# A change to a kernel

A Trainium2 kernel in raw Bass. Each change is traced through the code before it is run; then its result is given, and at the end why.

## The inputs

From the reference program:

~~~python
D_MODEL = 1024
BATCH = 1
SEQ = 256
DEPTH = 2
CHUNK = 64
Q_BLOCK = 128
HEAD_DIM = 64
A_Q_HEADS = D_MODEL // (2 * HEAD_DIM)
A_KV_HEADS = A_Q_HEADS // 4
WINDOW = 128
WINDOW_CHUNKS = WINDOW // CHUNK
B_HEADS = D_MODEL // (2 * HEAD_DIM)
C_HEADS = D_MODEL // HEAD_DIM
MEM_LEN = 256
MEM_HEADS = 4
MEM_HEAD_DIM = D_MODEL // MEM_HEADS
D_FF = 256 * ((8 * D_MODEL // 3 + 255) // 256)
N_EXPERTS = 8
TOP_K = 2
D_EXPERT = 7 * D_MODEL // 2
N_EVEN = (DEPTH + 1) // 2
N_ODD = DEPTH // 2
ALPHA = (2.0 * DEPTH) ** 0.25
BETA = (8.0 * DEPTH) ** -0.25
LN_EPS = 1e-5
FORGET_BIAS_INIT = 3.0
AB_SPLITS = (A_Q_HEADS * HEAD_DIM, A_KV_HEADS * HEAD_DIM, A_KV_HEADS * HEAD_DIM,
             B_HEADS * HEAD_DIM, B_HEADS * HEAD_DIM, B_HEADS * HEAD_DIM)
AB_IN = sum(AB_SPLITS)
AB_OUT = (A_Q_HEADS + B_HEADS) * HEAD_DIM
C_SPLITS = (C_HEADS * HEAD_DIM, C_HEADS * HEAD_DIM, C_HEADS * HEAD_DIM, C_HEADS)
C_IN = sum(C_SPLITS)
C_OUT = C_HEADS * HEAD_DIM
def setup_inputs(seed: int = 0) -> dict:
    key = jax.random.key(seed)
    ks = jax.random.split(key, 20)
    def nrm(k, shape, scale):
        return jax.random.normal(k, shape, jnp.float32) * scale
    d_inv = D_MODEL ** -0.5
    return {
        "x": nrm(ks[0], (BATCH, SEQ, D_MODEL), 1.0),
        "mem": nrm(ks[1], (BATCH, MEM_LEN, D_MODEL), 1.0),
        "ln_g": 1.0 + nrm(ks[2], (DEPTH, 3, D_MODEL), 0.02),
        "ln_b": nrm(ks[3], (DEPTH, 3, D_MODEL), 0.02),
        "mem_wq": nrm(ks[4], (DEPTH, D_MODEL, D_MODEL), d_inv),
        "mem_wkv": nrm(ks[5], (DEPTH, D_MODEL, 2 * D_MODEL), d_inv),
        "mem_wo": nrm(ks[6], (DEPTH, D_MODEL, D_MODEL), d_inv * BETA),
        "ab_w_in": nrm(ks[7], (N_EVEN, D_MODEL, AB_IN), d_inv),
        "ab_sinks": nrm(ks[8], (N_EVEN, A_Q_HEADS), 1.0),
        "ab_w_out": nrm(ks[9], (N_EVEN, AB_OUT, D_MODEL), AB_OUT ** -0.5 * BETA),
        "c_w_in": nrm(ks[10], (N_ODD, D_MODEL, C_IN), d_inv),
        "c_b_f": FORGET_BIAS_INIT + nrm(ks[11], (N_ODD, C_HEADS), 0.1),
        "c_w_out": nrm(ks[12], (N_ODD, C_OUT, D_MODEL), C_OUT ** -0.5 * BETA),
        "ffn_w_gate": nrm(ks[13], (N_EVEN, D_MODEL, D_FF), d_inv),
        "ffn_w_up": nrm(ks[14], (N_EVEN, D_MODEL, D_FF), d_inv),
        "ffn_w_down": nrm(ks[15], (N_EVEN, D_FF, D_MODEL), D_FF ** -0.5 * BETA),
        "moe_router": nrm(ks[16], (N_ODD, D_MODEL, N_EXPERTS), d_inv),
        "moe_w_gate": nrm(ks[17], (N_ODD, N_EXPERTS, D_MODEL, D_EXPERT), d_inv),
        "moe_w_up": nrm(ks[18], (N_ODD, N_EXPERTS, D_MODEL, D_EXPERT), d_inv),
        "moe_w_down": nrm(ks[19], (N_ODD, N_EXPERTS, D_EXPERT, D_MODEL), D_EXPERT ** -0.5 * BETA),
    }
def setup_inputs(seed=0):
    import zlib
    import numpy as np
    out = dict(_drawn_inputs(seed))
    spreads = {}
    factors = {'ab_sinks': 7.991, 'c_b_f': 44.04}
    for name, (base, spread) in spreads.items():
        noise = np.random.default_rng([zlib.crc32(name.encode()), seed]).standard_normal(out[name].shape)
        drawn = base * np.exp(spread * noise) if base else spread * noise
        out[name] = __import__('jax').numpy.asarray(drawn.astype(out[name].dtype))
    for name, factor in factors.items():
        out[name] = (out[name] * factor).astype(out[name].dtype)
    return out
~~~

## The kernel

This version passes the check below. Parts that the changes do not touch are left out, as marked.

~~~python
import concourse.bass as bass
from concourse import mybir
from contextlib import ExitStack
F32 = mybir.dt.float32
F32R = mybir.dt.float32r
I32 = mybir.dt.int32
U32 = mybir.dt.uint32
ALU = mybir.AluOpType
ACT = mybir.ActivationFunctionType
AX_X = mybir.AxisListType.X
P = 128
BIG = 1e30
LN_EPS = 1e-5
def trunk(nc, x, mem, ln_g, ln_b, mem_wq, mem_wkv, mem_wo, ab_w_in, ab_sinks, ab_w_out,
          c_w_in, c_b_f, c_w_out, ffn_w_gate, ffn_w_up, ffn_w_down,
          moe_router, moe_w_gate, moe_w_up, moe_w_down, out):
    _, SEQ, D = x.shape
    DEPTH = ln_g.shape[0]
    TB = SEQ // P
# ... lines 20 to 24 left out
    CH = D // DH
# ... lines 26 to 28 left out
    NE = moe_router.shape[2]
    DE = moe_w_gate.shape[3]
    W = 512
# ... lines 32 to 35 left out
    TRI = 3 * P
    CK = 4
# ... lines 38 to 77 left out
    EJ = DE // W
    EK = DE // P
# ... lines 80 to 84 left out
    with ExitStack() as ctx:
# ... lines 86 to 105 left out
        X = take("X", [P, TB, D])
# ... lines 107 to 125 left out
        ident = take("ident", [P, P])
# ... lines 127 to 129 left out
        stats = take("stats", [P, TB, 2, 6])
        mean_var = take("mean_var", [P, TB, 2])
        rstd = take("rstd", [P, TB])
        var_eps = take("var_eps", [P, TB])
        newton = take("newton", [P, TB])
# ... lines 135 to 151 left out
        gb = at("gb", [P, 2, D], F32, o_v)
# ... lines 153 to 174 left out
        pickT = at("pickT", [P, TB * P], F32, o_region + 8 * EK * P + 4 * D)
# ... lines 176 to 180 left out
        pick = at("pick", [P, TB, P], F32, o_scr + 8 * W)
# ... lines 182 to 210 left out
        fin, is_fin, w_fin, last_job = (small[n] for n in ("fin", "is_fin", "w_fin", "last"))
# ... lines 212 to 217 left out
        def sem(name):
            if name not in sems:
                sems[name] = ctx.enter_context(nc.semaphore(name))
            return sems[name]
# ... lines 222 to 227 left out
        filled = [sem(f"filled{i}") for i in range(8)]
# ... lines 229 to 243 left out
        C_INDEX, C_TURN, C_COMBINE = 4, 4 * EJ + 4, 4 * EJ + EK // CK + 2
        def claim(eng, key, b, job=None, signal=True, wait=True):
            if claims[b] and wait:
                eng.wait_ge(emptied[b], claims[b] + (0 if job is None else JOB_CLAIMS[b] * job))
            claims[b] += 1
            signals[b] += signal
            fillings[key] = (b, claims[b], signals[b])
            return bank[b]
        def wait_filled(eng, key, job=None):
            b, _, n = fillings[key]
            eng.wait_ge(filled[b], n + (0 if job is None else JOB_SIGNALS[b] * job))
            return bank[b]
        def wait_emptied(eng, key, job=None):
            b, n, _ = fillings[key]
            eng.wait_ge(emptied[b], n + (0 if job is None else JOB_CLAIMS[b] * job))
        def bank_of(key):
            return bank[fillings[key][0]]
        def empties(ins, key):
            ins.then_inc(emptied[fillings[key][0]], 1)
# ... lines 263 to 295 left out
        def _(pe):
# ... lines 297 to 317 left out
            def product(name, lhs_hi, lhs_lo, between=None, ready=None, split_end=False):
                c0, sizes, cols = blocks[name]
# ... lines 320 to 324 left out
                last = len(sizes) - 1
# ... lines 326 to 339 left out
            def transposes(key, src, tiles, b0, ready=None):
                dst = [claim(pe, f"{key}.{q // 2}", b0 + q // 2) for q in range(0, tiles, 2)]
                for t in range(TB):
                    for k in range(tiles):
# ... lines 344 to 349 left out
                        if t == TB - 1 and (k % 2 or k == tiles - 1):
                            m.then_inc(filled[b0 + k // 2], 1)
            def narrow(name, w_h, w_l, n, ready, staged, sb):
# ... lines 353 to 361 left out
                m.then_inc(filled[4], 1)
# ... lines 363 to 367 left out
                m.then_inc(filled[5], 1)
            pe.wait_ge(sem("ident_made"), 1)
            for _ in range(8):
                nc.tensor.matmul(bank[7][:, 0:P], ident[:, :], ident[:, :], start=True, stop=True,
                                 skip_group_check=True)
# ... lines 373 to 377 left out
            for _ in range(8):
                nc.tensor.matmul(bank[7][:, 0:P], ident[:, :], ident[:, :], start=True, stop=True,
                                 skip_group_check=True)
# ... lines 381 to 385 left out
            for l in range(2):
# ... lines 387 to 397 left out
                for i, name in enumerate(names):
# ... lines 399 to 404 left out
                    if l == 1 and i == 0:
# ... lines 406 to 414 left out
                        m.then_inc(filled[4], 1)
# ... lines 416 to 420 left out
                def scores(p, l=l, us=us):
                    pair_of = (2 * p, 2 * p + 1)
                    d = [claim(pe, f"{l}s{i}", S_BANK[i]) for i in pair_of]
                    for cut in range(2):
                        for i in pair_of:
# ... lines 426 to 431 left out
                            else:
                                nc.tensor.matmul(d[i % 2][:, P:TRI], qT[:, P:SEQ], kT, start=True,
                                                 stop=True, skip_group_check=True)\
                                    .then_inc(filled[S_BANK[i]], 1)
                def second(i, l=l, us=us):
# ... lines 437 to 440 left out
                    for q in range(3):
                        m = nc.tensor.transpose(d[:, q * P:(q + 1) * P], src[:, q * P:(q + 1) * P],
                                                ident[:, :])
                    m.then_inc(filled[b], 1)
                def values(p, l=l, us=us):
# ... lines 446 to 452 left out
                    d = claim(pe, f"{l}o{p}", 7)
                    for kt in range(2):
                        for i in pair_of:
                            vcol, rows = us[i][4], slice(DH * (i % 2), DH * (i % 2) + DH)
                            v = V[:, kt, vcol:vcol + DH]
                            if kt == 0:
                                nc.tensor.matmul(d[rows, 0:SEQ], v, PT_t[i % 2][:, 0:SEQ], start=True,
                                                 stop=True, skip_group_check=True)
                            else:
                                m = nc.tensor.matmul(d[rows, P:SEQ], v, PT_t[i % 2][:, SEQ:TRI],
                                                     start=False, stop=True, skip_group_check=True)
                    m.then_inc(filled[7], 1)
# ... lines 465 to 468 left out
                def mem_kv(i, l=l, fill_outs=fill_outs, kv_pair=kv_pair):
                    for s, blk, k in KV_PIECES[l]:
# ... lines 471 to 473 left out
                        if k == 0:
                            p = (kv_pair + blk) % 2
                            fill_outs[blk] = [(t, claim(pe, f"{name}.{t}", 2 * p + t, signal=False))
# ... lines 477 to 500 left out
                def normed_T(key, n):
                    transposes(key, X, KT, 4, ready=[(sem("normed"), NORMED * n + 2 * (t + 1)) for t in range(TB)])
                def normed_T_beside(key, n, name):
                    p = pair[0] % 2
                    pair[0] += 1
                    outs = [(t, claim(pe, f"{name}.{t}", 2 * p + t, signal=False)) for t in range(TB)]
# ... lines 507 to 521 left out
                def m_scores(h, b, l=l):
                    wait_emptied(pe, f"{l}mq{h // 2}T.{h % 2}")
                    d = claim(pe, f"{l}ms{h}", b)
# ... lines 525 to 529 left out
                    m.then_inc(filled[b], 1)
                def m_turn(i, b, l=l):
                    pe.wait_ge(sem(f"m_ready{l}"), i + 1)
                    d = claim(pe, f"{l}mt{i}", b)
                    for mb in range(2):
                        for t in range(TB):
                            m = nc.tensor.transpose(
                                d[:, mb * SEQ + t * P:mb * SEQ + (t + 1) * P],
                                P_t[i % 2][:, t * SEQ + mb * P:t * SEQ + (mb + 1) * P], ident[:, :])
                    m.then_inc(filled[b], 1)
                def m_values(i, b, l=l):
                    wait_emptied(pe, f"{l}mt{i}")
                    d = claim(pe, f"{l}moT.{i}", b)
# ... lines 543 to 548 left out
                    m.then_inc(filled[b], 1)
                def begin(name):
                    p = pair[0] % 2
                    pair[0] += 1
                    return [(t, claim(pe, f"{name}.{t}", 2 * p + t, signal=False)) for t in range(TB)]
# ... lines 554 to 612 left out
            d = claim(pe, "places", 4)
            nc.tensor.matmul(d[:, 0:NE], tri_lt[:, :], taken[:, 0, :], start=True, stop=True,
                             skip_group_check=True)
            nc.tensor.matmul(d[:, NE:2 * NE], ones[:, :], taken[:, 0, :], start=True, stop=False,
                             skip_group_check=True)
            nc.tensor.matmul(d[:, NE:2 * NE], tri_lt[:, :], taken[:, 1, :], start=False, stop=True,
                             skip_group_check=True)
            for t in range(TB):
                m = nc.tensor.matmul(d[:, 2 * NE:3 * NE], ones[:, :], taken[:, t, :], start=(t == 0),
                                     stop=(t == 1), skip_group_check=True)
            m.then_inc(filled[4], 1)
            def pick_rows(tag):
                for half in range(2):
                    d = claim(pe, f"{tag}{half}", half)
                    for q in range(4):
                        k = 4 * half + q
                        for t in range(TB):
                            m = nc.tensor.matmul(d[:, q * P:(q + 1) * P], X[:, t, k * P:(k + 1) * P],
                                                 pick[:, t, :], start=(t == 0), stop=(t == 1),
                                                 skip_group_check=True)
                    m.then_inc(filled[half], 1)
            def index(tag, job):
                d = claim(pe, tag, 5, job)
                for t in range(TB):
                    m = nc.tensor.matmul(d[:, 0:1], pick[:, t, :], token_no[:, t:t + 1],
                                         start=(t == 0), stop=(t == 1), skip_group_check=True)
                m.then_inc(filled[5], 1)
            def turn(tag, job):
                for half in range(2):
                    d = claim(pe, f"{tag}{half}", half, job)
                    for q in range(4):
                        k = 4 * half + q
                        m = nc.tensor.transpose(d[:, q * P:(q + 1) * P], x_got[:, k * P:(k + 1) * P],
                                                ident[:, :])
                    m.then_inc(filled[half], 1)
            pe.wait_ge(sem("picked"), 1)
            pick_rows("xA")
            pe.wait_ge(sem("rounds_made"), 2)
# ... lines 651 to 662 stand in the diff
                for c in range(EC):
# ... lines 664 to 678 stand in the diff
                        if q % 2 == 0:
                            claim(pe, key, b, job, signal=False)
                        chunk_product(c, [(0, bank[b])], xe_hi, xe_lo, 4 * (q % 2), q % 2 == 0,
                                      q % 2 == 1, W, idx=idx, slot=E_SLOT[c], done=chunk_used)
                    else:
                        i, q = divmod(c - 4 * EJ, EK // CK)
                        if q == 0:
                            claim(pe, f"{z}ed{i}", 4 + i, job, signal=False)
# ... lines 687 to 691 left out
                    if c % 4 == 1 and 1 <= c // 4 <= EJ:
# ... lines 693 to 695 left out
                        d = claim(pe, f"{z}et{j}", b, job)
                        for q in range(4):
                            m = nc.tensor.transpose(d[:, q * P:(q + 1) * P],
                                                    e_h[j % 2][:, q * P:(q + 1) * P], ident[:, :])
                        m.then_inc(filled[b], 1)
                    if c == C_TURN and not z:
# ... lines 702 to 707 left out
            with pe.Fori(0, last) as job:
# ... lines 709 to 712 left out
            expert(last, "z")
        @block.sync
        def _(sp):
            for half in range(2):
                col = slice(half * W, (half + 1) * W)
                sp.dma_start(X[:, :, col], x[0][:, col].rearrange("(t p) d -> p t d", p=P))\
                  .then_inc(sem(f"x_in{half}"), 16)
            for c, (src, n, cols) in enumerate(chunks):
                if c == NSPL:
                    sp.dma_start(mem_tok[:, :, :], mem[0].rearrange("(t p) d -> p t d", p=P))\
                      .then_inc(sem("mem_in"), 16)
                if c >= NRAW:
                    sp.wait_ge(lo_made, c - NRAW + 1)
                dst = raw[c % NRAW][:, 0:n * cols].rearrange("p (k c) -> p k c", k=n)
                sp.dma_start(dst, src).then_inc(raw_in[c % NRAW], 16)
            def expert_chunks(e, job, first=False):
                for c in range(EC):
                    if first and c < NRAW:
                        sp.wait_ge(lo_made, N0 + c - NRAW + 1)
                    elif first and c == NRAW:
                        wait_filled(sp, "router0")
                    else:
                        sp.wait_ge(lo_made, N0 + c - NEXP + 1 + EC * job)
# ... lines 736 to 745 left out
                    sp.dma_start(raw_exp[s][:, :].rearrange("p (k c) -> p k c", k=CK), src)\
                      .then_inc(exp_in[s], 16)
            expert_chunks(0, 0, first=True)
            with sp.Fori(1, NE) as e:
                expert_chunks(e, e)
            sp.wait_ge(sem("rounds_made"), 1)
            n_rounds = sp.value_load(rounds[0:1, 0:1], min_val=1, max_val=2)
            with sp.If(n_rounds > 1):
                with sp.Fori(0, NE) as e:
# ... lines 755 to 765 stand in the diff
                return nc.gpsimd.affine_select(out=dst, in_=dst, pattern=[[step, width]],
                                               compare_op=op, fill=fill, base=base,
                                               channel_multiplier=cm)
            chain = [0]
            def link(ins):
                chain[0] += 1
                ins.then_inc(sem("pool_chain"), 1)
                pool.wait_ge(sem("pool_chain"), chain[0])
            link(nc.gpsimd.memset(ident[:, :], 0.0))
            mask(ident[:, :], P, 0, -1, 1, 1.0, ALU.not_equal).then_inc(sem("ident_made"), 1)
# ... lines 776 to 797 left out
            def ln_params(n):
# ... lines 799 to 803 left out
                pool.dma_start(gb[:, 0, :], ln_g[l, i].partition_broadcast(P)).then_inc(sem("ln_in"), 16)
                pool.dma_start(gb[:, 1, :], ln_b[l, i].partition_broadcast(P)).then_inc(sem("ln_in"), 16)
# ... lines 806 to 809 left out
            for i in range(AH):
                if i >= 2:
                    wait_emptied(pool, f"0s{i - 2}")
                nc.gpsimd.tensor_scalar(a_add[i % 2][:, :], dist[:, :], -(2.0 ** (-8.0 * (i + 1) / AH)) / SC,
                                        None, ALU.mult).then_inc(sem("a_add_made"), 1)
            def split(c):
# ... lines 816 to 818 left out
                nc.gpsimd.tensor_tensor(w_lo[c % NSPL][:, 0:n], raw[c % NRAW][:, 0:n],
                                        w_hi[c % NSPL][:, 0:n].bitcast(F32), ALU.subtract)\
# ... lines 821 to 842 left out
            for i in range(CH):
                pool.wait_ge(sem(f"gate_in{i % 3}"), 16 * (i // 3 + 1))
                for k in (0, SEQ):
                    ins = mask(c_add[i % 3][:, k:k + P], P, 0, -1, 1, -BIG)
                    ins.then_inc(sem("gate_masked"), 1)
# ... lines 848 to 861 left out
            for t in range(TB):
                pool.wait_ge(sem("normed"), NORMED * 4 + 2 * (t + 1))
                pool.dma_start(x_rows[t * P:(t + 1) * P, :], X[:, t, :]).then_inc(sem("x_kept"), 16)
# ... lines 865 to 870 left out
            def get_y(g):
                if g:
                    pool.wait_ge(sem("y_added"), g)
# ... lines 874 to 883 left out
            last = pool.value_load(last_job[0:1, 0:1], min_val=NE - 1, max_val=2 * NE - 1)
            with pool.Fori(0, last) as job:
                pool.wait_ge(sem("index_made"), job + 1)
                pool.sem_inc(sem("x_asked"), 1)
                get_x()
            for half in range(2):
                pool.wait_ge(sem(f"y_kept{half}"), 16 * last + 16)
                pool.sem_inc(sem("y_asked"), 1)
# ... lines 892 to 897 stand in the diff
            unused = [0]
            def copy(dst, src):
                return nc.scalar.activation(dst, src, ACT.Copy)
            def split(upto):
                while cursor[0] <= min(upto, N0 + NSPL):
                    c = cursor[0]
                    cursor[0] += 1
                    if c >= N0:
# ... lines 906 to 922 left out
            def start_rstd(n):
                preload(ACT.Sqrt)
                for t in range(TB):
                    act.wait_ge(sem("var_made"), 2 * n + t + 1)
                    nc.scalar.activation(rstd[:, t:t + 1], rstd[:, t:t + 1], ACT.Sqrt)\
# ... lines 928 to 933 left out
            def mv_evacuate(name, blk):
                wait_block(act, name)
                empties(copy(MV[:, 0, (blk - 2) * W:(blk - 1) * W], bank_of(f"{name}.0")[:, :]),
# ... lines 937 to 940 left out
            for l in range(2):
# ... lines 942 to 954 left out
                for i, name in enumerate(names):
# ... lines 956 to 960 left out
                    src = bank_of(key)
# ... lines 962 to 1009 left out
                def mem_evacuate(i, l=l):
                    if i in KV_DONE[l]:
# ... lines 1012 to 1015 left out
                        else:
# ... lines 1017 to 1020 left out
                            empties(copy(m_stage[:, 0, :], bank_of(f"{name}.0")[:, :]), f"{name}.0")
# ... lines 1022 to 1054 left out
                def mq_stage(i, l=l):
                    name = f"{l}mq{i}"
                    after(name)
                    empties(copy(stage[:, i, 0, :], bank_of(f"{name}.0")[:, :]), f"{name}.0")
                def m_first(h, l=l):
# ... lines 1060 to 1062 left out
                    b = bank_of(f"{l}ms{h}")
# ... lines 1064 to 1100 left out
                if l == 0:
# ... lines 1102 to 1107 left out
                    for j, (_, n) in enumerate(FB):
# ... lines 1109 to 1112 left out
                        for t in range(TB):
                            if j:
                                wait_emptied(act, f"0u{j - 1}.{t}")
                            nc.scalar.activation(act_g[:, t, 0:n], bank_of(f"0g{j}.{t}")[:, 0:n],
# ... lines 1117 to 1139 left out
            last = act.value_load(last_job[0:1, 0:1], min_val=NE - 1, max_val=2 * NE - 1)
            assert cursor[0] == N0 + NSPL + 1
            def expert(job, z):
                nc.scalar.preload_act_table_set("silu_and_others")
                for c in range(EC):
# ... lines 1145 to 1151 left out
                    if c < 4 * EJ and c % 4 == 1:
# ... lines 1153 to 1156 left out
                        nc.scalar.activation(e_g[j % 2][:, :], bank_of(f"{z}eg{j}")[:, :], ACT.Silu)\
                            .then_inc(emptied[fillings[f"{z}eg{j}"][0]], 1)
                    if c == 4 * EJ + EK // CK - 1 or c == EC - 1:
# ... lines 1160 to 1162 left out
                        copy(y[:, i * W:(i + 1) * W], bank_of(f"{z}ed{i}")[:, :])\
                            .then_inc(sem(f"y_made{i}"), 1)
                        act.wait_ge(sem(f"y_made{i}"), job + 1)
# ... lines 1166 to 1172 left out
                    if c % 4 == 2 and 1 <= c // 4 <= EJ:
                        j = c // 4 - 1
                        b = wait_filled(act, f"{z}et{j}", job)
                        copy(eT_hi[:, 4 * j:4 * j + 4, :].rearrange("p k s -> p (k s)"), b[:, :])\
                            .then_inc(sem("eT_hi_made"), 1)
                    if c == C_TURN and not z:
                        turned("xB", job)
            with act.Fori(0, last) as job:
# ... lines 1181 to 1188 stand in the diff
            chain = [0]
            t_hi = [0]
            tt = nc.vector.tensor_tensor
            def link(ins):
                chain[0] += 1
                ins.then_inc(sem("dve_chain"), 1)
                dve.wait_ge(sem("dve_chain"), chain[0])
            def copy(dst, src):
                return nc.vector.tensor_copy(dst, src)
            def split(upto):
                while cursor[0] <= min(upto, N0 + NSPL):
# ... lines 1200 to 1208 left out
                    tt(w_lo[s][:, 0:n], raw[c % NRAW][:, 0:n],
                       w_hi[s][:, 0:n].bitcast(F32), ALU.subtract).then_inc(lo_made, 1)
            def rest(dst, b, hi, key):
                t_hi[0] += 1
                dve.wait_ge(sem("t_hi"), t_hi[0])
                empties(tt(dst, b[:, :], hi.bitcast(F32), ALU.subtract), key)
            def split_to(key, hi, lo, tiles=range(4)):
                for q in tiles:
                    flat = "p k t -> p (k t)"
                    rest(lo[:, 2 * q:2 * q + 2, :].rearrange(flat), bank_of(f"{key}.{q}"),
# ... lines 1219 to 1222 left out
            def add_residual(name, half, t):
                key = f"{name}.{t}"
                xs = X[:, t, half * W:(half + 1) * W]
                empties(nc.vector.scalar_tensor_tensor(out=xs, in0=xs, scalar=ALPHA,
                                                       in1=bank_of(key)[:, :], op0=ALU.mult,
                                                       op1=ALU.add), key)
                wait_emptied(dve, key)
                link(nc.vector.bn_stats(stats[:, t, half, :], xs))
            def norm(n, t):
                xt, r, w = X[:, t, :], rstd[:, t:t + 1], newton[:, t:t + 1]
                v = var_eps[:, t:t + 1]
                link(nc.vector.bn_aggr(mean_var[:, t, :],
                                       stats[:, t, :, :].rearrange("p a b -> p (a b)")))
                link(nc.vector.tensor_scalar(v, mean_var[:, t, 1:2], LN_EPS, None, ALU.add))
                nc.vector.reciprocal(r, v).then_inc(sem("var_made"), 1)
                dve.wait_ge(sem("ln_in"), 32 * (n + 1))
                link(nc.vector.scalar_tensor_tensor(out=xt, in0=xt, scalar=mean_var[:, t, 0:1],
                                                    in1=gb[:, 0, :], op0=ALU.subtract, op1=ALU.mult))
                dve.wait_ge(sem("rstd_made"), 2 * n + t + 1)
                link(nc.vector.tensor_scalar(w, r, r, v, ALU.mult, ALU.mult))
                link(nc.vector.tensor_scalar(w, w, -0.5, 1.5, ALU.mult, ALU.add))
                link(tt(r, r, w, ALU.mult))
                for half in range(2):
                    c = slice(half * W, (half + 1) * W)
                    nc.vector.scalar_tensor_tensor(out=xt[:, c], in0=xt[:, c], scalar=r,
                                                   in1=gb[:, 1, c], op0=ALU.mult, op1=ALU.add)\
# ... lines 1249 to 1266 left out
            def mv_evacuate(name, blk):
                wait_block(dve, name)
                empties(copy(MV[:, 1, (blk - 2) * W:(blk - 1) * W], bank_of(f"{name}.1")[:, :]),
# ... lines 1270 to 1276 left out
            nc.vector.scalar_tensor_tensor(out=dist[:, :], in0=dist[:, :], scalar=-1.0, in1=dist[:, :],
                                           op0=ALU.mult, op1=ALU.max)\
                .then_inc(sem("dist_abs"), 1)
            dve.wait_ge(sem("sink_in"), 16)
            link(nc.vector.tensor_scalar(neg_sinks[:, :], sinks[:, :], -1.0, None, ALU.mult))
            for l in range(2):
                names = [n for n, *_ in QKV[l]]
                if l == 1:
# ... lines 1285 to 1287 left out
                    for t in range(TB):
                        ins = tt(softp[:, t, :], b[:, t * CH:(t + 1) * CH], gate_b[:, :], ALU.add)
                        if t == 0:
                            link(ins)
                    empties(ins, "f")
                    wait_emptied(dve, "f")
                    link(nc.vector.tensor_scalar(softp[:, :, :], softp[:, :, :], -1.0, None, ALU.mult))
# ... lines 1295 to 1297 left out
                    link(tt(softp[:, :, :], softp[:, :, :], softp_t[:, :, :], ALU.max))
                    nc.vector.tensor_scalar(softp[:, :, :], softp[:, :, :], 1.0 / SC, None, ALU.mult)\
# ... lines 1300 to 1307 left out
                for i, name in enumerate(names):
# ... lines 1309 to 1313 left out
                    src = bank_of(key)
# ... lines 1315 to 1340 left out
                def first(i, l=l, us=us):
# ... lines 1342 to 1344 left out
                    if kind == "B":
                        if i < AH + 2:
                            dve.wait_ge(sem(f"probs_made{l}"), 2 * (i - 1))
                        ins = tt(S[:, 0:TRI], b[:, 0:TRI], b_add[:, :], ALU.add)
                        ins.then_inc(sem("z_made"), 1)
# ... lines 1350 to 1362 left out
                    for t, (a, z) in enumerate(((0, P), (P, TRI))):
                        ins = nc.vector.tensor_tensor_reduce(
                            S[:, a:z], b[:, a:z], added[:, a:z], 1.0, -BIG, ALU.add, ALU.max,
                            row_max[:, i % 2, t:t + 1])
                    empties(ins, key)
                    wait_emptied(dve, key)
                    if kind == "A":
                        nc.vector.tensor_scalar(neg_max[:, i % 2, :], row_max[:, i % 2, :], -SC,
                                                neg_sinks[:, h:h + 1], ALU.mult, ALU.min)\
                            .then_inc(sem(f"max_made{l}"), 1)
                    else:
                        nc.vector.tensor_scalar(neg_max[:, i % 2, :], row_max[:, i % 2, :], -SC, None,
                                                ALU.mult).then_inc(sem(f"max_made{l}"), 1)
                def first_end(i, l=l, us=us):
                    S, Pb = S_t[i % 2], P_t[i % 2]
                    if us[i][0] != "B":
# ... lines 1379 to 1381 left out
                        if us[i][0] == "A":
                            dve.wait_ge(sem("sink_made"), i + 1)
                            link(tt(inv, total, sink_exp[:, g, :, n], ALU.add))
                            total = inv
                        link(nc.vector.reciprocal(inv, total))
                        nc.vector.tensor_scalar(Pb[:, 0:P], Pb[:, 0:P], row_inv[:, 0, n:n + 1], None,
                                                ALU.mult)
                        nc.vector.tensor_scalar(Pb[:, P:TRI], Pb[:, P:TRI], row_inv[:, 1, n:n + 1], None,
                                                ALU.mult).then_inc(sem(f"p_ready{l}"), 1)
                        return
                    dve.wait_ge(sem("rest_made"), i - AH + 1)
                    for a, b in ((P, TRI), (0, P)):
                        back = slice(b - 1, a - 1 if a else None, -1)
                        ins = nc.vector.tensor_tensor_scan(
                            S[:, back], S[:, back], ones[:, 0:1].broadcast_to([P, b - a]), 1.0,
                            ALU.mult, ALU.mult)
                        if a:
                            link(ins)
                    link(ins)
                    tt(Pb[:, 0:TRI - 1], Pb[:, 0:TRI - 1], S[:, 1:TRI], ALU.mult)\
# ... lines 1402 to 1404 left out
                def mem_evacuate(i, l=l):
                    if i in KV_DONE[l]:
# ... lines 1407 to 1410 left out
                        else:
# ... lines 1412 to 1415 left out
                            empties(copy(m_stage[:, 1, :], bank_of(f"{name}.1")[:, :]), f"{name}.1")
# ... lines 1417 to 1445 left out
                def mq_stage(i, l=l):
                    name = f"{l}mq{i}"
                    after(name)
                    empties(copy(stage[:, i, 1, :], bank_of(f"{name}.1")[:, :]), f"{name}.1")
                def m_max(h, l=l):
# ... lines 1451 to 1456 left out
                    nc.vector.tensor_scalar(neg_max[:, h % 2, :], row_max[:, h % 2, :], -MSC, None,
                                            ALU.mult).then_inc(sem(f"m_max_made{l}"), 1)
                def m_norm(h, l=l):
                    dve.wait_ge(sem(f"m_probs_made{l}"), 2 * (h + 1))
                    link(nc.vector.reciprocal(row_inv[:, :, h], row_sum[:, 0, :, h]))
                    for t in range(TB):
                        p = P_t[h % 2][:, t * SEQ:(t + 1) * SEQ]
                        ins = nc.vector.tensor_scalar(p, p, row_inv[:, t, h:h + 1], None, ALU.mult)
                    ins.then_inc(sem(f"m_ready{l}"), 1)
# ... lines 1466 to 1482 left out
                if l == 1:
                    dve.wait_ge(sem("r_hi"), 1)
                    tt(r_lo[:, :, :], r_w[:, :, :], r_hi[:, :, :].bitcast(F32), ALU.subtract)\
# ... lines 1486 to 1490 left out
                if l == 0:
                    def h_lo(j):
                        for q in range(FB[j][1] // (2 * P)):
                            k = 4 * j + 2 * q
                            flat = "p k t -> p (k t)"
                            rest(hT_lo[:, k:k + 2, :].rearrange(flat), bank_of(f"0h{j}T.{q}"),
                                 hT_hi[:, k:k + 2, :].rearrange(flat), f"0h{j}T.{q}")
                    for j, (_, n) in enumerate(FB):
# ... lines 1499 to 1503 left out
                        for t in range(TB):
# ... lines 1505 to 1508 left out
                            empties(tt(h_tok[j % 2][:, t, 0:n], bank_of(f"0u{j}.{t}")[:, 0:n],
                                       act_g[:, t, 0:n], ALU.mult), f"0u{j}.{t}")
# ... lines 1511 to 1513 left out
                    tt(f_lo[:, :, :], f_w[:, :, :], f_hi[:, :, :].bitcast(F32), ALU.subtract)\
# ... lines 1515 to 1529 left out
            link(nc.vector.tensor_scalar(best_f[:, :, :], best_i[:, :, :], 1.0, None, ALU.add))
            expert = slot_no[:, 0:NE].unsqueeze(1).broadcast_to([P, TB, NE])
            tt(hot1[:, :, :], expert, best_f[:, :, 0:1].broadcast_to([P, TB, NE]), ALU.is_equal)
            link(tt(hot2[:, :, :], expert, best_f[:, :, 1:2].broadcast_to([P, TB, NE]), ALU.is_equal))
            tt(taken[:, :, :], hot1[:, :, :], hot2[:, :, :], ALU.add).then_inc(sem("taken_made"), 1)
            tt(gap[:, :], best[:, :, 1], best[:, :, 0], ALU.subtract).then_inc(sem("gap_made"), 1)
            link(nc.vector.memset(place[:, :, :], 0.0))
            b = wait_filled(dve, "places")
            link(nc.vector.scalar_tensor_tensor(
                out=place[:, :, 0:NE], in0=b[:, 0:2 * NE].rearrange("p (t e) -> p t e", t=TB), scalar=1.0,
                in1=taken[:, :, :], op0=ALU.add, op1=ALU.mult))
            def picks(nxt):
                for t in range(TB):
                    ins = nc.vector.tensor_scalar(pick[:, t, :], slot_no[:, :], place[:, t, nxt], None,
                                                  ALU.is_equal)
                ins.then_inc(sem("picked"), 1)
# ... lines 1546 to 1548 left out
            def turned(tag, job):
                for half in range(2):
# ... lines 1551 to 1554 left out
                    empties(tt(xe_lo[:, 4 * half:4 * half + 4, :].rearrange(flat), b[:, :],
                               hi.bitcast(F32), ALU.subtract), f"{tag}{half}")
            dve.wait_ge(sem("tokens_made"), 1)
            picks(slice(0, 1))
            nc.vector.tensor_scalar(place[:, :, NE:2 * NE], place[:, :, 0:NE], -float(P), None, ALU.add)
            link(nc.vector.tensor_reduce(most[:, :], bank_of("places")[:, 2 * NE:3 * NE], AX_X, ALU.max))
            nc.vector.nop().then_inc(emptied[4], 1)
            link(nc.vector.tensor_scalar(most[:, :], most[:, :], float(P), 1.0, ALU.is_gt, ALU.add))
            copy(rounds[:, :], most[:, :]).then_inc(sem("rounds_made"), 1)
            nc.vector.tensor_scalar(last_job[:, :], most[:, :], float(NE), -1.0, ALU.mult, ALU.add)\
# ... lines 1565 to 1569 left out
            last = dve.value_load(last_job[0:1, 0:1], min_val=NE - 1, max_val=2 * NE - 1)
            def row_numbers():
                tt(mine[:, 0, :, :], hot1[:, :, :], place[:, :, 0:NE], ALU.mult)
                link(tt(mine[:, 1, :, :], hot2[:, :, :], place[:, :, 0:NE], ALU.mult))
                link(nc.vector.tensor_reduce(nth[:, :, :], mine[:, :, :, :], AX_X, ALU.add))
                link(nc.vector.tensor_scalar(late[:, :, :], nth[:, :, :], float(P), float((NE - 1) * P),
                                             ALU.is_gt, ALU.mult))
                link(tt(nth[:, :, :], nth[:, :, :], late[:, :, :], ALU.add))
                for i in range(2):
                    for t in range(TB):
                        ins = nc.vector.tensor_scalar(late[:, i, t:t + 1], best_f[:, t, i:i + 1], float(P),
                                                      -float(P + 1), ALU.mult, ALU.add)
                link(ins)
                link(tt(nth[:, :, :], nth[:, :, :], late[:, :, :], ALU.add))
                dve.wait_ge(sem("rounds_made"), 2)
                link(nc.vector.tensor_scalar(fin[:, :], most[:, :], float(NE * P), -float(P), ALU.mult, ALU.add))
                link(nc.vector.tensor_scalar(is_fin[:, :, :], nth[:, :, :], fin[:, 0:1], None, ALU.is_ge))
                link(tt(late[:, :, :], nth[:, :, :], is_fin[:, :, :], ALU.mult))
                link(tt(nth[:, :, :], nth[:, :, :], late[:, :, :], ALU.subtract))
                for i in range(2):
                    for t in range(TB):
                        ins = copy(row_i[t][i][:, :], nth[:, i, t:t + 1])
                ins.then_inc(sem("rows_made"), 1)
            def gate_weights():
                dve.wait_ge(sem("gap_exp"), 1)
                link(nc.vector.tensor_scalar(g1[:, :], gap[:, :], 1.0, None, ALU.add))
                link(nc.vector.reciprocal(g1[:, :], g1[:, :]))
                link(tt(g2[:, :], g1[:, :], gap[:, :], ALU.mult))
                for i, g in enumerate((g1, g2)):
                    ins = tt(w_fin[:, i, :], g[:, :], is_fin[:, i, :], ALU.mult)
                link(ins)
# ... lines 1601 to 1606 stand in the diff
                xs, n = X[:, t, half * W:(half + 1) * W], TB * half + t
                for i, g in enumerate((g1, g2)):
                    dve.wait_ge(sem(f"y_got{i}"), 16 * (n + 1))
                    link(nc.vector.scalar_tensor_tensor(
# ... lines 1611 to 1624 stand in the diff
                    idx = N0 + c + EC * job
                    if c < 4 * EJ and c % 4 == 3:
                        j = c // 4
                        dve.wait_ge(chunk_used, idx + 1)
                        wait_emptied(dve, f"{z}eg{j}", job)
                        if j >= 2:
                            wait_filled(dve, f"{z}et{j - 2}", job)
                        ins = tt(e_h[j % 2][:, :], bank_of(f"{z}eu{j}")[:, :], e_g[j % 2][:, :], ALU.mult)
                        ins.then_inc(sem("e_hidden"), 1)
                        dve.wait_ge(sem("e_hidden"), EJ * job + j + 1)
                        nc.vector.nop().then_inc(emptied[fillings[f"{z}eu{j}"][0]], 1)
                    def w_split(n, job=job):
                        r, s = n % NEXP, E_SLOT[n % EC]
                        dve.wait_ge(hi_made, N0 + n + 1 + EC * job)
                        tt(w_lo[s][:, :], raw_exp[r][:, :], w_hi[s][:, :].bitcast(F32),
                           ALU.subtract).then_inc(lo_made, 1)
                    for n in E_SPLIT[c]:
                        if n < EC or not z:
                            w_split(n)
                    if c % 4 == 2 and 1 <= c // 4 <= EJ:
                        j = c // 4 - 1
                        dve.wait_ge(sem("eT_hi_made"), EJ * job + j + 1)
                        empties(tt(eT_lo[:, 4 * j:4 * j + 4, :].rearrange("p k s -> p (k s)"),
                                   bank_of(f"{z}et{j}")[:, :],
                                   eT_hi[:, 4 * j:4 * j + 4, :].rearrange("p k s -> p (k s)").bitcast(F32),
# ... lines 1650 to 1656 stand in the diff
                        nc.vector.nop().then_inc(emptied[fillings["pT"][0]], 1)
                    if c == C_INDEX + 1 and not z:
                        indexed("iB", job)
                        dve.wait_ge(sem("index_made"), job + 1)
                        nc.vector.nop().then_inc(emptied[fillings["iB"][0]], 1)
                    if c == C_TURN and not z:
                        turned("xB", job)
                    if z and c == 2:
                        row_numbers()
                    if z and c == 6:
                        gate_weights()
# ... lines 1668 to 1701 stand in the diff
def kernel(**inputs):
    import numpy as _np
    import concourse.bacc as _bacc
    from concourse import mybir as _mybir
    from concourse.bass_utils import run_bass_kernel_spmd as _run
    nc = _bacc.Bacc("TRN2", target_bir_lowering=False, num_devices=1)
    arrays, args = {}, []
    for name in _INS:
# ... lines 1710 to 1718 left out
~~~

## The check

Each version is built for the chip and then run in the instruction-level simulator with its race detector on. The run must end, and the outputs must be finite and agree with the reference within bounds. A version can fail by a data race, a semaphore race, a deadlock, NaN or inf, wrong values, a read of memory that it has not written, or a refusal by the build. The simulator fills memory that was never written with NaN and refuses most reads of bytes that still belong to an earlier tile.

## Change 1, to the kernel above

~~~diff
--- before.py
+++ after.py
@@ -651,12 +651,16 @@
             last = pe.value_load(last_job[0:1, 0:1], min_val=NE - 1, max_val=2 * NE - 1)
             before = [list(claims), list(signals)]
             def combine(half, job):
+                d = [claim(pe, f"c{half}{t}", 2 * half + t, job) for t in range(TB)]
+                if half:
+                    pe.wait_ge(sem("y_added"), 2 * TB)
+                    for t in range(TB):
+                        nc.tensor.matmul(d[t][:, :], ident[:, :], X[:, t, W:2 * W], start=True, stop=False,
+                                         skip_group_check=True)
+                pe.wait_ge(sem(f"y_made{half}"), job + 1)
                 for t in range(TB):
-                    d = claim(pe, f"c{half}{t}", 2 * half + t, job)
-                    if t == 0:
-                        pe.wait_ge(sem(f"y_made{half}"), job + 1)
-                    nc.tensor.matmul(d[:, :], pickT[:, t * P:(t + 1) * P], y[:, half * W:(half + 1) * W],
-                                     start=True, stop=True, skip_group_check=True)\
+                    nc.tensor.matmul(d[t][:, :], pickT[:, t * P:(t + 1) * P], y[:, half * W:(half + 1) * W],
+                                     start=(half == 0), stop=True, skip_group_check=True)\
                         .then_inc(filled[2 * half + t], 1)
             def expert(job, z):
                 start = list(claims)
@@ -664,15 +668,15 @@
                     idx = N0 + c + EC * job
                     if c < 2:
                         pe.wait_ge(emptied[c], start[c] + JOB_CLAIMS[c] * job)
-                    if c == C_INDEX:
+                    if c == C_INDEX and not z:
                         pe.wait_ge(sem("picked"), job + 2)
-                        if z:
-                            d = claim(pe, "pT", 5, job)
-                            for t in range(TB):
-                                m = nc.tensor.transpose(d[:, t * P:(t + 1) * P], pick[:, t, :], ident[:, :])
-                            m.then_inc(filled[5], 1)
-                        else:
-                            index("iB", job)
+                        index("iB", job)
+                    if c == C_TURN and z:
+                        pe.wait_ge(sem("pick_scaled"), 1)
+                        d = claim(pe, "pT", 5, job)
+                        for t in range(TB):
+                            m = nc.tensor.transpose(d[:, t * P:(t + 1) * P], pick[:, t, :], ident[:, :])
+                        m.then_inc(filled[5], 1)
                     if c < 4 * EJ:
                         j, q = c // 4, c % 4
                         key, b = (f"{z}eg{j}", j % 2) if q < 2 else (f"{z}eu{j}", 2 + j % 2)
@@ -755,11 +759,13 @@
                     expert_chunks(e, e + NE)
             with sp.Else():
                 sp.nop()
+            out_rows = out[0].rearrange("(t p) d -> p t d", p=P)
             for t in range(TB):
-                sp.wait_ge(sem("out_made"), t + 1)
-                sp.dma_start(out[0].rearrange("(t p) d -> p t d", p=P)[:, t, :], X[:, t, :])\
-                  .then_inc(sem("out_done"), 16)
-            sp.wait_ge(sem("out_done"), 16 * TB)
+                sp.wait_ge(sem("upper_made"), t + 1)
+                sp.dma_start(out_rows[:, t, W:2 * W], X[:, t, W:2 * W]).then_inc(sem("out_done"), 16)
+                sp.wait_ge(sem("lower_made"), t + 1)
+                sp.dma_start(out_rows[:, t, 0:W], X[:, t, 0:W]).then_inc(sem("out_done"), 16)
+            sp.wait_ge(sem("out_done"), 2 * 16 * TB)
         @block.gpsimd
         def _(pool):
             def mask(dst, width, base, step, cm, fill, op=ALU.is_ge):
@@ -892,6 +898,14 @@
             pool.wait_ge(sem("rows_made"), 1)
             for g in range(2 * TB):
                 get_y(g)
+            for t in range(TB):
+                xs = X[:, t, 0:W]
+                pool.wait_ge(sem("means_made"), t + 1)
+                link(nc.gpsimd.scalar_tensor_tensor(out=xs, in0=xs, scalar=mean_var[:, t, 0:1],
+                                                    in1=gb[:, 0, 0:W], op0=ALU.subtract, op1=ALU.mult))
+                pool.wait_ge(sem("rstds_refined"), t + 1)
+                nc.gpsimd.scalar_tensor_tensor(out=xs, in0=xs, scalar=rstd[:, t:t + 1], in1=gb[:, 1, 0:W],
+                                               op0=ALU.mult, op1=ALU.add).then_inc(sem("lower_made"), 1)
         @block.scalar
         def _(act):
             cursor = [0]
@@ -1181,8 +1195,10 @@
                 expert(job, "")
             expert(last, "z")
             preload(ACT.Sqrt)
-            act.wait_ge(sem("vars_made"), 1)
-            nc.scalar.activation(rstd[:, :], rstd[:, :], ACT.Sqrt).then_inc(sem("rstds_made"), 1)
+            for t in range(TB):
+                act.wait_ge(sem("vars_made"), t + 1)
+                nc.scalar.activation(rstd[:, t:t + 1], rstd[:, t:t + 1], ACT.Sqrt)\
+                    .then_inc(sem("rstds_made"), 1)
         @block.vector
         def _(dve):
             cursor = [0]
@@ -1601,6 +1617,10 @@
                 for i, g in enumerate((g1, g2)):
                     tt(g[:, :], g[:, :], w_fin[:, i, :], ALU.subtract)
                 link(tt(w_fin[:, 2, :], w_fin[:, 0, :], w_fin[:, 1, :], ALU.add))
+                for t in range(TB):
+                    ins = nc.vector.tensor_scalar(pick[:, t, :], pick[:, t, :], w_fin[:, 2, t:t + 1], None,
+                                                  ALU.mult)
+                ins.then_inc(sem("pick_scaled"), 1)
                 dve.wait_ge(sem("x_kept"), 16 * TB)
                 link(nc.vector.tensor_scalar(X[:, :, :], X[:, :, :], ALPHA, None, ALU.mult))
             def add_got(half, t):
@@ -1611,14 +1631,12 @@
                         out=xs, in0=y_got[i][:, :], scalar=g[:, t:t + 1], in1=xs,
                         op0=ALU.mult, op1=ALU.add))
                 nc.vector.nop().then_inc(sem("y_added"), 1)
-            def add_last(half, job):
+            def add_last(job):
                 for t in range(TB):
-                    xs = X[:, t, half * W:(half + 1) * W]
-                    b = wait_filled(dve, f"c{half}{t}", job)
-                    link(nc.vector.scalar_tensor_tensor(
-                        out=xs, in0=b[:, :], scalar=w_fin[:, 2, t:t + 1], in1=xs,
-                        op0=ALU.mult, op1=ALU.add))
-                    ins = nc.vector.bn_stats(stats[:, t, half, :], xs)
+                    xs = X[:, t, 0:W]
+                    b = wait_filled(dve, f"c0{t}", job)
+                    link(tt(xs, b[:, :], xs, ALU.add))
+                    ins = nc.vector.bn_stats(stats[:, t, 0, :], xs)
                 link(ins)
             def expert(job, z):
                 for c in range(EC):
@@ -1650,7 +1668,7 @@
                                    ALU.subtract), f"{z}et{j}")
                     if c == 0:
                         picks(bass.ds(job, 1) if z else bass.ds(job + 1, 1))
-                    if c == C_INDEX + 1 and z:
+                    if c == C_TURN + 1 and z:
                         b = wait_filled(dve, "pT", job)
                         link(copy(pickT[:, :], b[:, 0:TB * P]))
                         nc.vector.nop().then_inc(sem("pickT_made"), 1)
@@ -1668,34 +1686,36 @@
                     if z and c in C_GOT:
                         add_got(*C_GOT[c])
                     if z and c == C_COMBINE + 1:
-                        add_last(0, job)
+                        add_last(job)
             with dve.Fori(0, last) as job:
                 expert(job, "")
             expert(last, "z")
-            add_last(1, last)
-            for t in range(TB):
-                ins = nc.vector.bn_aggr(mean_var[:, t, :],
-                                        stats[:, t, :, :].rearrange("p a b -> p (a b)"))
-            link(ins)
-            link(nc.vector.tensor_scalar(var_eps[:, :], mean_var[:, :, 1], LN_EPS, None, ALU.add))
-            nc.vector.reciprocal(rstd[:, :], var_eps[:, :]).then_inc(sem("vars_made"), 1)
             dve.wait_ge(sem("ln_in"), 32 * 6)
-            def centre(t):
-                return nc.vector.scalar_tensor_tensor(
-                    out=X[:, t, :], in0=X[:, t, :], scalar=mean_var[:, t, 0:1], in1=gb[:, 0, :],
-                    op0=ALU.subtract, op1=ALU.mult)
-            centre(0)
-            dve.wait_ge(sem("rstds_made"), 1)
-            link(tt(newton[:, :], rstd[:, :], rstd[:, :], ALU.mult))
-            link(tt(newton[:, :], newton[:, :], var_eps[:, :], ALU.mult))
-            link(nc.vector.tensor_scalar(newton[:, :], newton[:, :], -0.5, 1.5, ALU.mult, ALU.add))
-            link(tt(rstd[:, :], rstd[:, :], newton[:, :], ALU.mult))
-            for t in range(TB):
-                if t:
-                    link(centre(t))
-                nc.vector.scalar_tensor_tensor(out=X[:, t, :], in0=X[:, t, :], scalar=rstd[:, t:t + 1],
-                                               in1=gb[:, 1, :], op0=ALU.mult, op1=ALU.add)\
-                    .then_inc(sem("out_made"), 1)
+            def variance(t):
+                b = wait_filled(dve, f"c1{t}", last)
+                link(nc.vector.bn_stats(stats[:, t, 1, :], b[:, :]))
+                nc.vector.bn_aggr(mean_var[:, t, :], stats[:, t, :, :].rearrange("p a b -> p (a b)"))\
+                    .then_inc(sem("means_made"), 1)
+                dve.wait_ge(sem("means_made"), t + 1)
+                v = var_eps[:, t:t + 1]
+                link(nc.vector.tensor_scalar(v, mean_var[:, t, 1:2], LN_EPS, None, ALU.add))
+                nc.vector.reciprocal(rstd[:, t:t + 1], v).then_inc(sem("vars_made"), 1)
+            def upper_half(t):
+                xs, r, w = X[:, t, W:2 * W], rstd[:, t:t + 1], newton[:, t:t + 1]
+                link(nc.vector.scalar_tensor_tensor(
+                    out=xs, in0=bank_of(f"c1{t}")[:, :], scalar=mean_var[:, t, 0:1], in1=gb[:, 0, W:2 * W],
+                    op0=ALU.subtract, op1=ALU.mult))
+                dve.wait_ge(sem("rstds_made"), t + 1)
+                link(nc.vector.tensor_scalar(w, r, r, var_eps[:, t:t + 1], ALU.mult, ALU.mult))
+                link(nc.vector.tensor_scalar(w, w, -0.5, 1.5, ALU.mult, ALU.add))
+                tt(r, r, w, ALU.mult).then_inc(sem("rstds_refined"), 1)
+                dve.wait_ge(sem("rstds_refined"), t + 1)
+                nc.vector.scalar_tensor_tensor(out=xs, in0=xs, scalar=r, in1=gb[:, 1, W:2 * W],
+                                               op0=ALU.mult, op1=ALU.add).then_inc(sem("upper_made"), 1)
+            variance(0)
+            upper_half(0)
+            variance(1)
+            upper_half(1)
 _INS = ["x", "mem", "ln_g", "ln_b", "mem_wq", "mem_wkv", "mem_wo", "ab_w_in", "ab_sinks", "ab_w_out",
         "c_w_in", "c_b_f", "c_w_out", "ffn_w_gate", "ffn_w_up", "ffn_w_down",
         "moe_router", "moe_w_gate", "moe_w_up", "moe_w_down"]
~~~

### Trace

1. Hunks in order.
 - PE `combine`: both claims move to the front. Half 1 gains identity matmuls of `X[:, t, W:2W]` into banks 2 and 3, and the `pickT` matmuls of half 1 use `start=False`.
 - PE `expert`: the `pT` transpose moves from c = `C_INDEX` to c = `C_TURN`, still bank 5. It waits `pick_scaled` in place of `picked`.
 - sync: four output DMAs behind `upper_made` and `lower_made`; the final `out_done` wait is 64.
 - gpsimd: the lower half of the last norm, two ops per t.
 - scalar: Sqrt per column, waits `vars_made` t + 1.
 - vector: `pick` scaled in `gate_weights`; `add_last` handles only half 0, without the weight; the pT copy moves to `C_TURN + 1`; the tail is rewritten as `variance` and `upper_half`.

2. Constants: DE = 3584, so EJ = 7, EK = 28, EK // CK = 7. Down chunks follow 28 gate/up chunks; two halves of 7 give c = 28..41, so EC = 42 by the printed divmod. `C_INDEX` = 4, `C_TURN` = 32, `C_COMBINE` = 37.

3. Can the later `pT` collide in bank 5? `ed0` is claimed in bank 4 at c = 28 and `ed1` in bank 5 at c = 28 + 7 = 35. `pT` at c = 32 precedes `ed1`, as it did at c = 4. The per-bank claim order seen in print is therefore unchanged. DVE reads the bank at c = 33, links the copy, then its nop raises `emptied[5]`, for which the `ed1` claim waits. The bank of `et` is in a left-out line, but `et` ran beside `ed0` already and its last transpose is at c = 29. Bank 5 closes on `emptied[fillings["pT"][0]]`.

4. Does `pick_scaled` come in time, and does the scaled `pick` hold the right value? `gate_weights` runs on DVE at z, c = 6. The PE reaches c = 32 later in its stream, and nothing DVE needs up to c = 6 comes from a later PE step. `pick` was written at c = 0 by `picks`, without a link; `row_numbers` at c = 2 then has many links, each a wait on a later DVE instruction, and DVE is a strict FIFO. `link(tt(w_fin[:, 2, :], ...))` orders the weight before its use as a pointer scalar. Only the second scaling carries the increment; it completes behind the first in that FIFO. In z, printed code no longer reads `pick` unscaled: `index` is guarded by `not z`.

5. Algebra: `pick[token, t, slot]` times `w_fin[token, 2, t]`, transposed, gives `pickT[slot, token]` times that token's weight. The matmul then yields weight times y, matching the removed `scalar=w_fin[:, 2, t:t + 1]`. `add_last` with a plain ADD is thus equivalent. `pick` now lives to c = 32 at `o_scr + 8*W`; whether another buffer shares those bytes is in left-out lines, so no finding rests on it. `pickT` is written later than before and read at the same place, so its live interval only shrinks.

6. Does the PE wait for `pickT` before `combine(0)`? The wait on `pickT_made` stands in left-out lines. The increment now comes from DVE c = 33, and `combine(0)` must precede DVE's `add_last` at c = 38; a wait next to the combine is satisfiable. Nothing printed contradicts it.

7. Could `combine(1)` deadlock on `y_added` >= 4? It is followed by a wait for `y_made1`, which ACT raises at c = EC - 1 = 41, so it can only finish after the PE's down products. `add_got` raises `y_added` once for each of (half, t), four in total, needing `y_got` from the pool. The pool waits `y_kept` of jobs before the last and `y_added` g for g = 1..3. Neither needs `combine(1)`. The chain is y_got 0, y_added 1, …, y_added 4, without a loop.

8. Is X upper final when the identity matmul reads it? `link(... X ... ALPHA)` at c = 6, then each `add_got` links its STTs before the nop increment. At y_added = 4, both columns of both halves are done. `add_last` afterwards touches only columns 0:W, disjoint from W:2W.

9. Accumulation in banks 2 and 3: t = 0 identity starts bank 2, t = 1 identity starts bank 3, then `pickT` products with `start=(half == 0)` = False add. The Trainium skill's PSUM page says a first matmul clears the bits of its whole 2 KiB bank on the written quadrants; the two groups occupy separate banks, so neither clears the other. Each output is 512 fp32, one bank. `ident` and X are F32 in SBUF. Prior contents were `eu` products, guarded by the claims.

10. DVE tail, t = 0. `wait_filled(c10)` comes after the third matmul of `combine(1)`; PE matmuls complete in program order (TensorE page), so both identity reads of X have finished before `upper_half` overwrites X. While DVE reads bank 2, the PE may write bank 3: no collision. `bn_stats` is linked; `stats[:, 0, 0, :]` was covered by `link(ins)` in `add_last`. `bn_aggr` raises `means_made` to 1 and DVE waits for 1. `var_eps` is linked, `reciprocal` raises `vars_made`.

11. ACT then takes `rstd[:, 0:1]`, raising `rstds_made` to 1. DVE's centring is linked, then waits 1. Newton: w = r·r·v, w = 1.5 − 0.5w, r = r·w, the form `norm` uses. The increment sits on r, and DVE waits `rstds_refined` 1 before using it. For t = 1 all four counts become 2, each with a single incrementing engine; columns are disjoint from t = 0.

12. Pool: is `gb` loaded for it? There is no `ln_in` wait there, yet `dve.wait_ge(sem("ln_in"), 32 * 6)` precedes the first `means_made` increment, so waiting on `means_made` carries it. X lower was last written in `add_last`, linked before `means_made`. `rstd` is read after `rstds_refined`. The first op is linked before the second reads xs. DVE writes only W:2W meanwhile. Its operands are all in SBUF, so the PSUM ban does not apply. Is `scalar_tensor_tensor` with a pointer scalar accepted on this engine? The Trainium skill does not say; the elementwise family is described as running there, and the existing code issues its `tensor_scalar` and `tensor_tensor`. This remains the build risk.

13. Removed waits: the z wait on `picked` is replaced by the stronger `pick_scaled`. The old single `vars_made`/`rstds_made` gates became per-column ones. `out_made` has no remaining printed user. Output: upper and lower DMAs each have a gate; 4 × 16 = 64 = `2 * 16 * TB`, and only the full total is waited for.

14. Weighing: no certain fault is met. The riskiest new access is `upper_half` overwriting `X[:, t, W:2W]` read by the identity matmul, closed by `wait_filled(dve, f"c1{t}", last)`. What remains is engine acceptance of the pool op and unseen aliasing of `pick`. The forecast is a pass.

Verdict before the run: it passes the check (chance of passing: 80 in 100).

### Result

The version was refused by the build.

~~~text
ValueError: I-6731: Engine Pool is invalid for TensorScalarPtr instruction. Must be DVE. A scalar_tensor_tensor runs only on the Vector engine (DVE), and the compiler refuses the program. Use nc.vector.scalar_tensor_tensor
  line 1736, in kernel: trunk(nc, *args)
  line 769, in trunk: @block.gpsimd
  line 904, in _: link(nc.gpsimd.scalar_tensor_tensor(out=xs, in0=xs, scalar=mean_var[:, t, 0:1],
~~~

## Trying a fix

Step 12 left this open as the build risk; the message settles it: Pool is refused at line 904, where `scalar_tensor_tensor` becomes TensorScalarPtr. The second pool call, with `rstd`, has the same slip. A repair must keep the lower half on Pool through `tensor_tensor`, already issued there in `split`.

~~~diff
--- before.py
+++ after.py
@@ -902,9 +902,9 @@
                 xs = X[:, t, 0:W]
                 pool.wait_ge(sem("means_made"), t + 1)
-                link(nc.gpsimd.scalar_tensor_tensor(out=xs, in0=xs, scalar=mean_var[:, t, 0:1],
-                                                    in1=gb[:, 0, 0:W], op0=ALU.subtract, op1=ALU.mult))
+                link(nc.gpsimd.tensor_tensor(xs, xs, mean_var[:, t, 0:1].broadcast_to([P, W]), ALU.subtract))
+                link(nc.gpsimd.tensor_tensor(xs, xs, gb[:, 0, 0:W], ALU.mult))
                 pool.wait_ge(sem("rstds_refined"), t + 1)
-                nc.gpsimd.scalar_tensor_tensor(out=xs, in0=xs, scalar=rstd[:, t:t + 1], in1=gb[:, 1, 0:W],
-                                               op0=ALU.mult, op1=ALU.add).then_inc(sem("lower_made"), 1)
+                link(nc.gpsimd.tensor_tensor(xs, xs, rstd[:, t:t + 1].broadcast_to([P, W]), ALU.mult))
+                nc.gpsimd.tensor_tensor(xs, xs, gb[:, 1, 0:W], ALU.add).then_inc(sem("lower_made"), 1)
         @block.scalar
         def _(act):
~~~

Each refused call becomes two `tensor_tensor` calls in the same order of arithmetic, with `[P, 1]` columns broadcast as `ones` already is on Vector. No TensorScalarPtr remains from these lines. Every intermediate write of `xs` is linked, and `lower_made` still rises once per t. The broadcast operand on Pool is new there. The larger risk is a fault the refusal hid, such as another tile likely sharing the bytes of `pick` or bank 5. Chance of passing: 82 in 100.

The patched version passed the check.

The run confirms that the build accepts the patched Pool lines and that the simulated outputs agree; the patched version was not run on a chip. The patch cures the fault and keeps the lower half on Pool, giving up the fused form: four operations per `t` for two. "A repair must keep the lower half on Pool" is too strict: the message itself offers `nc.vector.scalar_tensor_tensor`, which would also cure the refusal but take that arithmetic back to Vector. "Each refused call" is loose: the message names one. The forecast's sharing of `pick` or bank 5 guessed at left-out lines.

## Why change 1 failed

The rule that decides the case comes from the build's own message: this operation belongs to the Vector engine alone, whatever its operands or waits. Before the change the last norm's centring and scaling stood in the vector block, and Pool's printed arithmetic used `tensor_scalar` with an immediate and `tensor_tensor`. The patched version stays within that last form, with the per-row values broadcast.

On a chip. The build refuses this version, so no program exists and nothing reaches a chip.

On a chip. The build refuses this version, so no program exists and nothing reaches a chip.

The trace in hindsight. Step 12 went wrong. It asked the right question, "Is `scalar_tensor_tensor` with a pointer scalar accepted on this engine?", then let it stand because "the existing code issues its `tensor_scalar` and `tensor_tensor`". Those are other operations. The printed Pool `tensor_scalar` takes the immediate `-(2.0 ** (-8.0 * (i + 1) / AH)) / SC`, so it is no precedent. Every printed `scalar_tensor_tensor` in the kernel before the change stands on `nc.vector`, and the change puts the first printed one on `nc.gpsimd`; that was the printed sign. Step 14 then named engine acceptance as a remaining risk and still forecast a pass.

To carry over. When a change moves an operation to another engine, check that exact instruction for that engine: `scalar_tensor_tensor` is accepted only on the Vector engine, and working `tensor_scalar` or `tensor_tensor` calls on Pool are no evidence for it.
